# A change to a kernel

A Trainium2 kernel in raw Bass. Each change is traced through the code before it is run; then its result is given, and at the end why.

## The inputs

From the reference program:

~~~python
D_MODEL = 1024
BATCH = 1
SEQ = 256
DEPTH = 2
GRID_W = 64
CTX_LEN = 256
N_MIXERS = 4
DIFF_MIXER = 0
NA_MIXER = 1
GQA_MIXER = 2
CONV_MIXER = 3
HEAD_DIM = 64
ATTN_SCALE = HEAD_DIM ** -0.5
DIFF_HEADS = D_MODEL // (2 * HEAD_DIM)
NA_HEADS = D_MODEL // HEAD_DIM
NA_WR = 8
NA_WC = 16
NA_QC = 16
NA_KC = NA_QC + NA_WC
GQA_Q_HEADS = D_MODEL // HEAD_DIM
GQA_KV_HEADS = 4
GQA_GROUP = GQA_Q_HEADS // GQA_KV_HEADS
ROPE_THETA = 10000.0
Q_BLOCK = 128
CONV_WIDTH = 3
N_EXPERTS = 16
N_GROUPS = 4
GROUP_SIZE = N_EXPERTS // N_GROUPS
GROUP_SCORE_TOPK = 2
TOPK_GROUPS = 1
TOP_K = 2
EXPERT_FF = 512
NORM_EPS = 1e-6
NEG_INF = -1e30
kernel_name = 'hybrid_interleaved_diffusion_trunk_shared_router_moe'
_drawn_inputs = setup_inputs
def setup_inputs(seed: int = 0) -> dict:
    key = jax.random.key(seed)
    keys = iter(jax.random.split(key, 64))
    def nrm(shape, scale):
        return jax.random.normal(next(keys), shape, jnp.float32) * scale
    def gain(shape):
        return 1.0 + nrm(shape, 0.02)
    n_a, n_b, n_c, n_d = (len(range(m, DEPTH, N_MIXERS)) for m in range(N_MIXERS))
    d = D_MODEL
    fan = d ** -0.5
    return {
        'x': nrm((BATCH, SEQ, d), 1.0),
        'c': nrm((BATCH, d), 1.0),
        'ctx': nrm((BATCH, CTX_LEN, d), 1.0),
        'c_ctx': nrm((d,), 1.0),
        'ada_w': nrm((DEPTH, d, 6 * d), 0.5 * fan),
        'ada_b': nrm((DEPTH, 6 * d), 0.02),
        'norm1_g': gain((DEPTH, d)),
        'norm2_g': gain((DEPTH, d)),
        'final_norm_g': gain((d,)),
        'diff_w_qkv': nrm((n_a, d, 3 * d), fan),
        'diff_w_o': nrm((n_a, d, d), fan),
        'diff_lambda_q1': nrm((n_a, HEAD_DIM), 0.1),
        'diff_lambda_k1': nrm((n_a, HEAD_DIM), 0.1),
        'diff_lambda_q2': nrm((n_a, HEAD_DIM), 0.1),
        'diff_lambda_k2': nrm((n_a, HEAD_DIM), 0.1),
        'diff_subln_g': gain((n_a, 2 * HEAD_DIM)),
        'na_w_qkv': nrm((n_b, d, 3 * d), fan),
        'na_w_o': nrm((n_b, d, d), fan),
        'na_rpb': nrm((n_b, NA_HEADS, 2 * NA_WR - 1, 2 * NA_WC - 1), 0.1),
        'gqa_w_qkv': nrm((n_c, d, (GQA_Q_HEADS + 2 * GQA_KV_HEADS) * HEAD_DIM), fan),
        'gqa_w_o': nrm((n_c, GQA_Q_HEADS * HEAD_DIM, d), fan),
        'gqa_q_norm_g': gain((n_c, HEAD_DIM)),
        'gqa_k_norm_g': gain((n_c, HEAD_DIM)),
        'conv_w_in': nrm((n_d, d, 3 * d), fan),
        'conv_w': nrm((n_d, CONV_WIDTH, d), CONV_WIDTH ** -0.5),
        'conv_w_out': nrm((n_d, d, d), fan),
        'router_w': nrm((d, N_EXPERTS), fan),
        'router_bias': nrm((N_EXPERTS,), 0.01),
        'moe_w_gate': nrm((DEPTH, N_EXPERTS, d, EXPERT_FF), fan),
        'moe_w_up': nrm((DEPTH, N_EXPERTS, d, EXPERT_FF), fan),
        'moe_w_down': nrm((DEPTH, N_EXPERTS, EXPERT_FF, d), EXPERT_FF ** -0.5),
    }
def setup_inputs(seed=0):
    import zlib
    import numpy as np
    out = dict(_drawn_inputs(seed))
    spreads = {}
    factors = {'final_norm_g': 9.164, 'diff_subln_g': 3.757, 'na_rpb': 25.848}
    for name, (base, spread) in spreads.items():
        noise = np.random.default_rng([zlib.crc32(name.encode()), seed]).standard_normal(out[name].shape)
        drawn = base * np.exp(spread * noise) if base else spread * noise
        out[name] = jnp.asarray(drawn.astype(out[name].dtype))
    for name, factor in factors.items():
        out[name] = (out[name] * factor).astype(out[name].dtype)
    return out
~~~

## The kernel

This version passes the check below. Parts that the changes do not touch are left out, as marked.

~~~python
import math
from contextlib import ExitStack
import numpy as np
import concourse.bass as bass
from concourse import mybir
F32 = mybir.dt.float32
F32R = mybir.dt.float32r
I32 = mybir.dt.int32
ALU = mybir.AluOpType
ACT = mybir.ActivationFunctionType
X_AXIS = mybir.AxisListType.X
P = 128
D = 1024
KC = D // P
SEQ = 256
CTX = 256
LAYERS = 2
TILES = (SEQ + CTX) // P
CTX_TILES = CTX // P
GRID_W = 64
GRID_H = SEQ // GRID_W
HD = 64
SCALE = HD ** -0.5
EPS = 1e-6
DIFF_HEADS = D // (2 * HD)
NA_HEADS = D // HD
NA_WR, NA_WC = 8, 16
RPB_H, RPB_W = 2 * NA_WR - 1, 2 * NA_WC - 1
ROPE_THETA = 10000.0
LAMBDA_INIT = 0.8 - 0.6 * math.exp(-0.3 * 0)
N_EXP, N_GRP = 16, 4
GRP = N_EXP // N_GRP
FF = 512
STRIP = 512
NEG = 1e30
NO_ROW = 100000
SLOTS = 64
GROUPS = P // SLOTS
MAX_BLOCKS = N_EXP + (2 * (SEQ + CTX) - N_EXP) // SLOTS
BLK_COLS = MAX_BLOCKS + 1
LIMITS = 2 * (SEQ + CTX) // SLOTS // 2
TILES_OF = [list(range(TILES)), list(range(CTX_TILES, TILES))]
CONST_PARTS = [("ident", P), ("mirror", P), ("before", P), ("slot", SLOTS), ("half", 1), ("limit", LIMITS), ("block", BLK_COLS), ("rev_expert", N_EXP),
# ... lines 44 to 49 left out
CONST_COLS = _at
VEC_ROWS = {"c_ctx": (0, 8), "c": (8, 16), "norm1": (16, 32), "norm2": (32, 48), "subln": (48, 49)}
N_VEC = 49
def constants():
    t = np.zeros((P, CONST_COLS), np.float32)
    def put(name, a):
        lo, hi = CONST_AT[name]
        t[:, lo:hi] = a
# ... lines 58 to 83 left out
def build_trunk(nc, x, c, ctx, c_ctx, ada_w, ada_b, norm1_g, norm2_g, final_norm_g, diff_w_qkv, diff_w_o,
# ... lines 85 to 87 left out
    with ExitStack() as stack:
        def sb(name, shape, dt=F32):
            return stack.enter_context(nc.sbuf_tensor(name, shape, dt))
        def sem(name):
            return stack.enter_context(nc.semaphore(name))
        with ExitStack() as shared:
            def part(name, shape):
                return shared.enter_context(nc.sbuf_tensor(name, shape, F32R))
# ... lines 96 to 106 left out
        with nc.sbuf_tensor("expert_sets", [P, 2, 3, KC * STRIP], F32) as expert_sets:
# ... lines 108 to 115 left out
        qT = sb("qT", [P, KC, TILES * P])
        kT = sb("kT", [P, KC, TILES * P])
        bias = sb("bias", [P, NA_HEADS, 6, GRID_W])
# ... lines 119 to 128 left out
        att = sb("att", [P, 4, 8])
# ... lines 130 to 135 left out
        ps = stack.enter_context(nc.psum_tensor("ps", [P, 8, 512], F32))
        vec_rows = val[:, 1, 0:P]
        adab_rows = val[:, 2, 0:P]
        lam_in = val[:, 3, 0:4 * HD].rearrange("p (a b) -> p a b", b=HD)
        NORM_AT = {"1 of 0": 0, "sub": TILES, "2 of 0": TILES + 1, "1 of 1": 2 * TILES + 1, "2 of 1": 3 * TILES + 1}
        def norm_step(name):
            return NORM_AT[name] + 1
        def squares(name):
            return NORM_AT[name] + (name == "1 of 0")
        FG = FF // GROUPS
        DG = D // GROUPS
        blk_in = qT[:, 0, :]
        blk_inT = qT[:, 1, :].rearrange("p (k t) -> p k t", t=P)
        blk_silu = qT[:, 2, 0:FG]
        blk_act = qT[:, 3, 0:FG]
        blk_actT = qT[:, 4, 0:FG].rearrange("p (k t) -> p k t", t=P)
        blk_out = kT[:, 0, :]
        q_odd0 = bias[:].rearrange("p h r c -> p (h r c)")[:, 0:KC * TILES * P].rearrange("p (k t) -> p k t", k=KC)
        last_gate0 = [bias[:].rearrange("p h r c -> p (h r c)")[:, s * D:(s + 1) * D] for s in range(2)]
        oh_slot = kT[:, 2, :].rearrange("p (q s) -> p q s", s=SLOTS)
        oh_blk = kT[:, 3:5, :].rearrange("p a b -> p (a b)").rearrange("p (i q s) -> p i q s", i=2, s=BLK_COLS)
        above = kT[:, 4, :]
        rt = kT[:, 5:7, :].rearrange("p a b -> p (a b)").rearrange("p (i w) -> p i w", w=TILES * N_EXP)
        slot_tab = rt[:, 0, 0:2 * BLK_COLS]
        ones = kT[:, 1, 0:P]
        h_dram = [nc.dram_tensor(f"h_rows_{l}", [TILES * P, D], F32).ap() for l in range(LAYERS)]
        y_dram = [nc.dram_tensor(f"expert_rows_{l}", [2 * TILES * P, D], F32).ap() for l in range(LAYERS)]
        mod_dram = [nc.dram_tensor(f"mod_rows_{l}", [96, P], F32) for l in range(LAYERS)]
        def const(name, n=None):
            lo, hi = CONST_AT[name]
            return cst[:, lo:hi]
# ... lines 167 to 175 left out
        s_set = sem("fills_done")
# ... lines 177 to 181 left out
        s_v = sem("vector_steps")
# ... lines 183 to 202 left out
        s_qc = [sem(f"qk_turned_copied_{l}") for l in range(LAYERS)]
        s_sc = [sem(f"scores_{l}") for l in range(LAYERS)]
        s_nm = [sem(f"maxima_{l}") for l in range(LAYERS)]
        s_ex = [sem(f"exps_{l}") for l in range(LAYERS)]
# ... lines 207 to 253 left out
        QKV = [diff_w_qkv, na_w_qkv]
        WO = [diff_w_o, na_w_o]
        ADA, ADA_QKV, ADA_ATT, ATT_STEP = 12, 4, 16, 3
# ... lines 257 to 264 left out
            def add(kind, j, entry, slot=None):
                global_slot = (plan_l[-1][4] + 1) % 3 if plan_l else slot_of_next
                index[kind, j] = len(plan_l)
                plan_l.append(entry + (global_slot if slot is None else slot,))
            def add_ada(a, slot=None):
                add("ada", a, (ada_w[a // ADA], a % ADA, s_ada, a + 1), slot)
            def add_qkv(g, slot=None):
                last = max(n for n, (gg, _) in enumerate(jobs) if gg == g)
                add("qkv", g, (QKV[l][0], g, s_qm[l], last + 1), slot)
# ... lines 274 to 293 left out
        def strip(l, j):
            return ring[:, strips[l][j][4]]
        def before_in_slot(l, slot, j):
            return max((i for i in range(j) if strips[l][i][4] == slot), default=None)
        def expert_slot(l, w):
            return (strips[l][-1][4] + 1 + w) % 3
        def expert_strip(l, w, which):
            return expert_sets[:, which, expert_slot(l, w), :].rearrange("p (k n) -> p k n", n=D if w == 2 else STRIP)
        def wait_strip(eng, l, j):
            slot = strips[l][j][4]
            eng.wait_ge(s_ld[l][slot], 16 * sum(entry[4] == slot for entry in strips[l][:j + 1]))
# ... lines 305 to 309 left out
        HALF_STRIPS = 2 * (6 + 2)
        HALF_INPUTS = [4 + 2 * len(t) for t in TILES_OF]
        def split_wo(eng, l, j):
            st = at[l]["wo", j]
            for half in range(2):
                ks = slice(half * KC // 2, (half + 1) * KC // 2)
                if eng is nc.scalar:
                    wait_strip(eng, l, st)
                    eng.wait_ge(s_sc[l], len(units[l]))
                    eng.copy(wo_high[:, j, ks], strip(l, st)[:, ks]).then_inc(s_whi, 1)
                else:
                    eng.wait_ge(s_whi, HALF_STRIPS * l + 12 + 2 * j + half + 1)
                    eng.tensor_tensor(w_low[:, strips[l][st][4], ks], strip(l, st)[:, ks], wo_high[:, j, ks],
                                      ALU.subtract).then_inc(s_wlo, 1)
        def split_out(eng, l, m):
            t = TILES_OF[l][m]
            for half in range(2):
                ks, cols = slice(half * KC // 2, (half + 1) * KC // 2), slice(t * P, (t + 1) * P)
                if eng is nc.scalar:
                    eng.wait_ge(s_oc[l], 2 * m + half + 1)
                    if m >= 2:
                        eng.wait_ge(s_wm[l], 2 * (m - 1))
                    eng.copy(o_high[:, m % 2, ks], hT[:, ks, cols]).then_inc(s_xhi, 1)
                else:
                    eng.wait_ge(s_xhi, sum(HALF_INPUTS[:l]) + 4 + 2 * m + half + 1)
                    eng.tensor_tensor(x_low[:, ks, cols], hT[:, ks, cols], o_high[:, m % 2, ks],
                                      ALU.subtract).then_inc(s_xlo, 1)
        def split_weights(eng, l, p, half):
# ... lines 338 to 342 left out
            if eng is nc.scalar:
# ... lines 344 to 348 left out
                elif p > 1:
                    first = [pos[0] for pos in qkv_pos[l]].index(p - 1)
                    eng.wait_ge(s_qm[l], first)
                eng.copy(high, strip(l, st)[:, ks]).then_inc(s_whi, 1)
            else:
                eng.wait_ge(s_whi, number + 1)
                eng.tensor_tensor(w_low[:, strips[l][st][4], ks], strip(l, st)[:, ks], high,
                                  ALU.subtract).then_inc(s_wlo, 1)
        def split_inputs(eng, l, s, half):
            ks, cols = slice(half * KC // 2, (half + 1) * KC // 2), slice(s * CTX, s * CTX + (CTX, SEQ)[s])
            number = sum(HALF_INPUTS[:l]) + 2 * s + half
            if eng is nc.scalar:
                for copied in (s_heA, s_heD):
                    eng.wait_ge(copied[l], s * KC // 2 + (half + 1) * KC // 4)
                eng.copy(x_high[:, ks, cols], hT[:, ks, cols]).then_inc(s_xhi, 1)
            else:
                eng.wait_ge(s_xhi, number + 1)
                eng.tensor_tensor(x_low[:, ks, cols], hT[:, ks, cols], x_high[:, ks, cols],
                                  ALU.subtract).then_inc(s_xlo, 1)
        STREAM_BANKS = [(0, 1, 2, 3), (2, 3, 6, 7)]
        def stream_in(eng, l, s):
            for half in range(2):
                j = 2 * half + (eng is nc.vector)
                eng.wait_ge(s_ht[l][s], j + 1)
                for c in range(2):
# ... lines 374 to 377 left out
                    if eng is nc.scalar:
                        eng.activation(dst, src, ACT.Identity, bias=shift, scale=scale).then_inc(s_heA[l], 1)
                    else:
                        eng.tensor_scalar(dst, src, scale, shift, ALU.mult, ALU.add).then_inc(s_heD[l], 1)
# ... lines 382 to 397 left out
        N_QK = [sum(i is not None for i in qk_index[l]) for l in range(LAYERS)]
        units = [[(t, h) for t in TILES_OF[0] for h in range(DIFF_HEADS)],
                 [(t, h) for t in TILES_OF[1] for h in range(NA_HEADS)]]
        def mod_banks(a):
            return (6, 7) if a < ADA_ATT else (6, 6)
        def mod_part(a):
            return bias[:].rearrange("p h r c -> p (h r c)")[:, KC * TILES * P:KC * TILES * P + STRIP]
        def key_tiles(t):
            return CTX_TILES if t < CTX_TILES else TILES
        NT = [len(t) for t in TILES_OF]
        HALF = D // 2
        VECTOR_LOADS = 7
        LATE_LOADS = 6
        block = stack.enter_context(nc.Block())
        @block.sync
        def _(sp):
            def small(dst, src):
                sp.dma_start(dst, src).then_inc(s_small, 16)
# ... lines 416 to 422 left out
            def load_strip(l, j):
                src, g, _, _, slot = strips[l][j]
                last = before_in_slot(l, slot, j)
                if last is not None:
                    _, _, used, value, _ = strips[l][last]
                    sp.wait_ge(used, value)
                sp.dma_start(strip(l, j), src.rearrange("(k p) n -> p k n", p=P)[:, :, g * STRIP:(g + 1) * STRIP]) \
                    .then_inc(s_ld[l][slot], 16)
            for j in range(2):
                load_strip(0, j)
            sp.dma_start(resid[:, 0:CTX_TILES], ctx.rearrange("a (t p) d -> p (a t) d", p=P)).then_inc(s_x, 16)
            sp.dma_start(resid[:, CTX_TILES:TILES], x.rearrange("a (t p) d -> p (a t) d", p=P)).then_inc(s_x, 16)
            load_strip(0, 2)
            for i, v in enumerate((diff_lambda_q1, diff_lambda_k1, diff_lambda_q2, diff_lambda_k2)):
                sp.dma_start(lam_in[:, i, :], v.broadcast_to([P, HD])).then_inc(s_late, 16)
            sp.dma_start(rbias[:], router_bias.partition_broadcast(P)).then_inc(s_late, 16)
            sp.dma_start(rw[:], router_w.rearrange("(k p) e -> p k e", p=P)).then_inc(s_late, 16)
            def load_rows(l, targets):
                for dst, piece, s in targets:
                    src = bass.AP(mod_dram[l], (piece * KC * 2 + s) * P, [[0, P], [2 * P, KC], [1, P]])
                    sp.dma_start(dst.rearrange("p (k n) -> p k n", n=P), src).then_inc(s_rows, 16)
# ... lines 444 to 453 left out
            def store_h(l, tiles):
                for n in tiles:
                    sp.wait_ge(s_h[l], n + 1)
                    sp.dma_start(h_dram[l][n * P:(n + 1) * P, :], tokm[:, TILES_OF[l][n]]).then_inc(s_hst[l], 16)
            def expert_weights(l, w, e, which):
                w_dram = (moe_w_gate, moe_w_up, moe_w_down)[w][l].rearrange("e (k p) n -> e p k n", p=P)
                sp.dma_start(expert_strip(l, w, which), w_dram[bass.ds(e, 1)].rearrange("a p k n -> p (a k) n")) \
                    .then_inc(m_wl[l][w], 16)
            def first_expert(l, ws):
                for w in ws:
                    _, _, used, value, _ = strips[l][before_in_slot(l, expert_slot(l, w), len(strips[l]))]
                    sp.wait_ge(used, value)
                    expert_weights(l, w, 0, 1)
# ... lines 467 to 491 left out
            def load_expert_rows(l, n):
                sp.wait_ge(m_sc[l], n * 16 + 32)
                for m, t in enumerate(TILES_OF[l]):
                    if m >= 2:
                        sp.wait_ge(s_cb[l], m - 1)
                    for k in range(2):
                        src = y_dram[l][k * TILES * P + m * P:k * TILES * P + (m + 1) * P, :]
                        sp.dma_start(val[:, 2 * (m % 2) + k], src).then_inc(s_yl[l][m % 2], 16)
            sp.wait_ge(s_modR, 2)
            sp.dma_start(mod_dram[1].ap(), mod_rows[:]).then_inc(s_modD, 16)
            sp.wait_ge(s_sc[0], len(units[0]))
            load_rows(0, [(last_gate0[s], 5, s) for s in range(2)])
            first_expert(0, (0,))
# ... lines 505 to 514 left out
            for par in range(2):
                for h in range(NA_HEADS):
                    src = bass.AP(na_rpb.tensor, h * RPB_H * RPB_W + (NA_WR - 1 - 2 - par) * RPB_W + NA_WC - GRID_W,
                                  [[1, GRID_W], [RPB_W, 6], [1, GRID_W]])
                    sp.dma_start(bias[par * GRID_W:(par + 1) * GRID_W, h], src).then_inc(s_bias, 16)
            for j in range(3, len(strips[1])):
                load_strip(1, j)
# ... lines 522 to 535 left out
        def _(pool):
            def in_turn():
                pool.sem_inc(s_turn, 1)
            fills = [0]
            def fill(dst, value):
                fills[0] += 1
                pool.memset(dst, value).then_inc(s_set, 1)
                pool.wait_ge(s_set, fills[0])
            fill(cond[:], 0.0)
            fill(qT[HD:P], 0.0)
            fill(q_odd0[0:HD], 0.0)
            for l in range(LAYERS):
                pool.wait_ge(s_wm[l], 2 * NT[l])
                fill(ones, 1.0)
                h_rows = h_dram[l][0:NT[l] * P].rearrange("n (g f) -> (n g) f", g=GROUPS)
                made = y_dram[l].rearrange("n (g f) -> (n g) f", g=GROUPS)
                pool.memset(blk_in, 0.0).then_inc(m_ix[l], 1)
                pool.wait_ge(m_ix[l], 1)
                pool.wait_ge(s_idx[l], 1)
                n = pool.value_load(plan[0:1, N_EXP:], min_val=1, max_val=MAX_BLOCKS)
# ... lines 556 to 589 left out
                in_turn()
                pool.indirect_dma_start(made, bass.IndirectOffsetOnAxis(ap=scatter_idx[:], axis=0), blk_out, None,
                                        bounds_check=last_made, oob_is_err=False).then_inc(m_sc[l], 16)
                if l == 0:
                    pool.wait_ge(m_dn[0], n + 1)
                    pool.wait_ge(m_xt[0], n + 1)
                    pool.wait_ge(m_xc[0], n + 1)
                    pool.wait_ge(m_ga[0], n * 16 + 16)
                    in_turn()
                    fill(qT[0:HD, :, 0:CTX], 0.0)
                    fill(qT[HD:P, :, CTX:], 0.0)
                    pool.wait_ge(s_small, 16 * VECTOR_LOADS)
                    pool.wait_ge(s_bias, 16 * 2 * NA_HEADS)
                    table = bias[:].rearrange("p h r c -> p (h r) c")
                    valid = const("valid").unsqueeze(1).to_broadcast([P, NA_HEADS * 6, GRID_W])
                    invalid = const("invalid").unsqueeze(1).to_broadcast([P, NA_HEADS * 6, GRID_W])
                    pool.tensor_tensor(table, table, valid, ALU.mult).then_inc(s_bias_done, 1)
                    pool.wait_ge(s_bias_done, 1)
                    pool.tensor_tensor(table, table, invalid, ALU.add).then_inc(s_bias_done, 1)
        @block.scalar
        def _(act):
            def square_rows(t, src, dst):
                act.activation(dst, src, ACT.Square, accum_out=stat[:, 0, t:t + 1]).then_inc(s_sq, 1)
            act.wait_ge(s_vec, 1)
            act.wait_ge(s_set, 1)
            for s in range(2):
                act.activation(cond[:, :, s], vec[:, 8 * s:8 * s + 8], ACT.Silu).then_inc(s_cond, 1)
            def copy_mod(a):
                act.wait_ge(s_ada, a + 1)
                if a >= 1:
                    act.wait_ge(s_adt, a)
                act.copy(mod_part(a), ps[:, mod_banks(a)[0]]).then_inc(s_adc, 1)
            def norm1(l, t):
                square_rows(t, resid[:, t], tokm[:, t])
                act.wait_ge(s_ms, norm_step(f"1 of {l}") + t)
                act.activation(stat[:, 2, t:t + 1], stat[:, 1, t:t + 1], ACT.Sqrt).then_inc(s_rt, 1)
            def weigh_first(l, m):
                act.wait_ge(s_yl[l][m % 2], 32 * (m // 2 + 1))
                y1 = val[:, 2 * (m % 2)]
                act.activation(y1, y1, ACT.Copy, scale=wts[:, 0, m:m + 1]).then_inc(s_w1[l], 1)
# ... lines 630 to 636 left out
            for l in range(LAYERS):
# ... lines 638 to 646 left out
                else:
                    for m in range(CTX_TILES, TILES):
                        weigh_first(0, m)
                    for t in range(CTX_TILES, TILES):
                        act.wait_ge(s_cb[0], t + 1)
                        norm1(1, t)
                def copy_turned(m, g, t):
                    act.wait_ge(s_qt[l], m + 1)
                    src = ps[:, 4 + m % 2].rearrange("p (k t) -> p k t", t=P)
                    kk = slice(4 * (g % 2), 4 * (g % 2) + 4)
                    if g >= 2:
                        act.copy(kT[:, kk, t * P:(t + 1) * P], src).then_inc(s_qc[l], 1)
                        return
                    if l == 1 and m == N_QK[1] - 4:
                        act.wait_ge(s_set, 6)
                    act.copy(qT[0:HD, kk, t * P:(t + 1) * P], src[0:HD])
                    odd, t0 = (q_odd0, t) if l == 0 else (qT, t - CTX_TILES)
                    act.copy(odd[HD:P, kk, t0 * P:(t0 + 1) * P], src[HD:P]).then_inc(s_qc[l], 1)
                last = None
                for n, (g, t) in enumerate(qkv_jobs[l]):
                    pos, job, is_last = qkv_pos[l][n]
                    if l == 1 and n == CTX_TILES:
                        stream_in(act, 1, 1)
                    if pos < 5 and job == (2 if pos == 0 else 1):
                        split_weights(act, l, pos + 1, 0)
                    if pos < 5 and is_last:
                        split_weights(act, l, pos + 1, 1)
                    if qkv_copy[l][n][0] == "act":
# ... lines 675 to 691 left out
                if l == 0:
                    def exps(u):
                        t, h = units[0][u]
                        nk = key_tiles(t) * P
                        act.wait_ge(s_nm[0], u + 1)
                        if u >= 3:
                            act.wait_ge(s_pt[0], u - 2)
                        for cc in range(2):
                            act.activation(hT[:, 2 * (u % 3) + cc, 0:nk], ps[:, 2 * (u % 2) + cc, 0:nk], ACT.Exp,
                                           bias=att[:, u % 3, cc:cc + 1],
                                           accum_out=att[:, u % 3, 4 + cc:5 + cc]).then_inc(s_ex[0], 1)
                    def copy_probs(u):
                        t, h = units[0][u]
                        nk = key_tiles(t) * P
                        act.wait_ge(s_pt[0], u + 1)
                        if u >= 2:
                            act.wait_ge(s_pv[0], u - 1)
                        act.copy(hT[:, 6 + u % 2, 0:nk], ps[:, (4, 7)[u % 2], 0:nk]).then_inc(s_pc[0], 1)
                    def copy_out(u):
                        t, h = units[0][u]
                        act.wait_ge(s_pv[0], u + 1)
                        act.activation(ps[:, 5, 2 * HD:4 * HD], ps[:, 5, 0:2 * HD], ACT.Square,
                                       accum_out=stat[:, 0, 8 * t + h:8 * t + h + 1]).then_inc(s_hs, 1)
                        act.copy(tokm[:, t, h * 2 * HD:(h + 1) * 2 * HD], ps[:, 5, 0:2 * HD]).then_inc(s_oe[0], 1)
                    U = len(units[0])
                    for u in range(U + 3):
# ... lines 718 to 727 left out
                else:
                    def copy_probs1(u):
                        act.wait_ge(s_pt[1], u + 1)
                        if u >= 2:
                            act.wait_ge(s_pv[1], u - 1)
                        act.copy(hT[:, 4 + u % 2], ps[:, (4, 7)[u % 2]]).then_inc(s_pc[1], 1)
                    U = len(units[1])
                    for u, (t, h) in enumerate(units[1]):
# ... lines 736 to 738 left out
                        act.activation(hT[:, u % 4], ps[:, u % 4], ACT.Exp, bias=att[:, u % 4, 0:1],
                                       accum_out=att[:, u % 4, 2:3]).then_inc(s_ex[1], 1)
                        if u >= 2:
                            copy_probs1(u - 2)
                    copy_probs1(U - 2)
                    copy_probs1(U - 1)
                def turned_out(m):
                    t = TILES_OF[l][m]
                    if l == 0 and m == 0:
                        act.wait_ge(s_lam, 3)
                    for hf in range(2):
                        act.wait_ge(s_ot[l], 2 * m + hf + 1)
                        dst = hT[:, 4 * hf:4 * hf + 4, t * P:(t + 1) * P]
                        src = ps[:, 4 + hf].rearrange("p (k t) -> p k t", t=P)
                        if l == 0:
                            act.activation(dst, src, ACT.Copy, scale=subln[:, 0:1]).then_inc(s_oc[l], 1)
                        else:
                            act.copy(dst, src).then_inc(s_oc[l], 1)
                def norm2(m):
                    t = TILES_OF[l][m]
                    act.wait_ge(s_we[l], 2 * m + 2)
                    act.wait_ge(s_ot[l], 2 * m + 2)
                    square_rows(t, resid[:, t], tokm[:, t])
                    act.wait_ge(s_ms, norm_step(f"2 of {l}") + m)
                    act.activation(stat[:, 2, t:t + 1], stat[:, 1, t:t + 1], ACT.Sqrt).then_inc(s_rt, 1)
                def turned_h(m):
                    t = TILES_OF[l][m]
                    act.wait_ge(s_h2t[l], 2 * m + 1)
                    act.copy(hT[:, 0:4, t * P:(t + 1) * P],
                             ps[:, 2].rearrange("p (k t) -> p k t", t=P)).then_inc(s_h2A[l], 1)
# ... lines 769 to 785 left out
                def block_inT():
                    act.copy(blk_inT, ps[:, 2].rearrange("p (k t) -> p k t", t=P)).then_inc(m_xc[l], 1)
                act.wait_ge(m_xt[l], 1)
                block_inT()
# ... lines 790 to 810 left out
        def _(dve):
            steps = [0]
            def step(ins):
                steps[0] += 1
                ins.then_inc(s_v, 1)
                dve.wait_ge(s_v, steps[0])
            def sync(ins, s, counts={}):
                counts[s.name] = counts.get(s.name, 0) + 1
                ins.then_inc(s, 1)
                dve.wait_ge(s, counts[s.name])
# ... lines 821 to 825 left out
            def mean_square(dst, src, n):
                return ts(dst, src, 1.0 / n, EPS, ALU.mult, ALU.add)
            def sum_mod(a):
                dve.wait_ge(s_adt, a + 1)
                part = ps[:, mod_banks(a)[1]].rearrange("p (c q s) -> p c s q", q=4, s=32)[:, :, 0:2, :]
                j = a % ADA
                sync(dve.tensor_reduce(mod[:, a // ADA, 4 * j:4 * j + 4], part, X_AXIS, ALU.add), s_adr)
            def modulation(l, first, last):
                cols = slice(first * KC, last * KC)
                b = adab[:, 48 * l + first * KC:48 * l + last * KC].unsqueeze(2).to_broadcast([P, (last - first) * KC, 2])
                step(tt(mod[:, l, cols], mod[:, l, cols], b, ALU.add))
                for piece, gain in ((1, 16), (4, 32)):
                    if first <= piece < last:
                        g = vec[:, gain + 8 * l:gain + 8 * l + 8].unsqueeze(2).to_broadcast([P, KC, 2])
                        m = mod[:, l, piece * KC:(piece + 1) * KC]
                        step(stt(m, m, 1.0, g, ALU.add, ALU.mult))
                dve.sem_inc(s_mod, 1)
            def modulation_rows(l):
                dve.wait_ge(s_modT, l + 1)
                if l == 1:
                    dve.wait_ge(s_modD, 16)
                dve.tensor_copy(mod_rows[:], ps[0:96, 6, 0:P]).then_inc(s_modR, 1)
            def norm1(l, t):
                dve.wait_ge(s_sq, squares(f"1 of {l}") + t)
                sync(mean_square(stat[:, 1, t:t + 1], stat[:, 0, t:t + 1], D), s_ms)
                dve.wait_ge(s_rt, norm_step(f"1 of {l}") + t)
                step(dve.reciprocal(stat[:, 3, t:t + 1], stat[:, 2, t:t + 1]))
                ts(tokm[:, t], resid[:, t], stat[:, 3, t:t + 1], None, ALU.mult).then_inc(s_xn[l], 1)
            def row(l, piece, t):
                s = int(t >= CTX_TILES)
                if l == 0 and piece == 3:
                    return last_gate0[s]
                return rows[:, 2 * piece + s if l == 0 else piece]
            def add_experts(l, m):
                t = TILES_OF[l][m]
                dve.wait_ge(s_w1[l], m + 1)
                y1, y2 = val[:, 2 * (m % 2)], val[:, 2 * (m % 2) + 1]
                step(stt(y1, y2, wts[:, 1, m:m + 1], y1, ALU.mult, ALU.add))
                step(tt(y1, y1, row(l, 3, t), ALU.mult))
                sync(tt(resid[:, t], resid[:, t], y1, ALU.add), s_cb[l])
            for l in range(LAYERS):
# ... lines 867 to 924 left out
                if l == 0:
                    sum_mod(ADA_ATT - 1)
                    def maxima(u):
                        t, h = units[0][u]
                        nk = key_tiles(t) * P
                        dve.wait_ge(s_sc[0], u + 1)
                        if u >= 3:
                            dve.wait_ge(s_ex[0], 2 * (u - 2))
                        dve.tensor_reduce(att[:, u % 3, 0:2], ps[:, 2 * (u % 2):2 * (u % 2) + 2, 0:nk], X_AXIS, ALU.max,
                                          negate=True).then_inc(s_nm[0], 1)
                    def probs(u):
                        t, h = units[0][u]
                        nk = key_tiles(t) * P
                        a = att[:, u % 3]
                        dve.wait_ge(s_ex[0], 2 * u + 2)
                        step(dve.reciprocal(a[:, 6:8], a[:, 4:6]))
                        p0, p1 = hT[:, 2 * (u % 3), 0:nk], hT[:, 2 * (u % 3) + 1, 0:nk]
                        step(ts(p1, p1, a[:, 7:8], lam[:, 5:6], ALU.mult, ALU.mult))
                        stt(p0, p0, a[:, 6:7], p1, ALU.mult, ALU.add).then_inc(s_pr, 1)
                    U = len(units[0])
# ... lines 945 to 956 left out
                    dve.wait_ge(s_oe[0], U)
                    sync(mean_square(stat[:, 1], stat[:, 0], 2 * HD), s_ms)
                    dve.wait_ge(s_rt, norm_step("sub"))
                    step(dve.reciprocal(stat[:, 3], stat[:, 2]))
                    def normalise_heads(m):
                        o = tokm[:, m].rearrange("p (h d) -> p h d", d=2 * HD)
                        r = stat[:, 3, 8 * m:8 * m + 8].unsqueeze(2).to_broadcast([P, DIFF_HEADS, 2 * HD])
                        tt(o, o, r, ALU.mult).then_inc(s_on, 1)
                    normalise_heads(0)
                else:
                    dve.wait_ge(s_bias_done, 2)
                    def scale_out(u):
                        t, h = units[1][u]
                        step(dve.reciprocal(att[:, u % 4, 3:4], att[:, u % 4, 2:3]))
                        dve.wait_ge(s_pv[1], u + 1)
                        ts(tokm[:, t, h * HD:(h + 1) * HD], ps[:, 5 + u % 2, 0:HD], att[:, u % 4, 3:4], None,
                           ALU.mult).then_inc(s_oe[1], 1)
                    for u, (t, h) in enumerate(units[1]):
                        a = att[:, u % 4]
                        lo = 2 - 2 * (t - CTX_TILES)
                        dve.wait_ge(s_sc[1], u + 1)
                        loc = ps[:, u % 4, CTX:CTX + SEQ]
                        step(tt(loc, loc, bias[:, h, lo:lo + GRID_H].rearrange("p r c -> p (r c)"), ALU.add))
                        dve.tensor_reduce(a[:, 0:1], ps[:, u % 4], X_AXIS, ALU.max, negate=True).then_inc(s_nm[1], 1)
                        if u >= 3:
                            scale_out(u - 3)
                    for u in range(len(units[1]) - 3, len(units[1])):
                        scale_out(u)
                split_wo(dve, l, 0)
# ... lines 986 to 996 left out
                def add_out(m, hf):
                    t = TILES_OF[l][m]
                    j = 2 * m + hf
                    cols = slice(hf * HALF, (hf + 1) * HALF)
                    dve.wait_ge(s_wm[l], j + 1)
                    step(tt(val[:, 0, cols], ps[:, j % 2], row(l, 0, t)[:, cols], ALU.mult))
                    sync(tt(resid[:, t, cols], resid[:, t, cols], val[:, 0, cols], ALU.add), s_we[l])
                def norm2(m):
                    t = TILES_OF[l][m]
                    dve.wait_ge(s_sq, squares(f"2 of {l}") + m)
                    sync(mean_square(stat[:, 1, t:t + 1], stat[:, 0, t:t + 1], D), s_ms)
                    dve.wait_ge(s_rt, norm_step(f"2 of {l}") + m)
                    step(dve.reciprocal(stat[:, 3, t:t + 1], stat[:, 2, t:t + 1]))
                    step(stt(tokm[:, t], resid[:, t], stat[:, 3, t:t + 1], row(l, 2, t), ALU.mult, ALU.mult))
                    sync(tt(tokm[:, t], tokm[:, t], row(l, 1, t), ALU.add), s_h[l])
                def turned_h(m):
                    t = TILES_OF[l][m]
                    dve.wait_ge(s_h2t[l], 2 * m + 2)
                    dve.tensor_copy(hT[:, 4:8, t * P:(t + 1) * P],
                                    ps[:, 3].rearrange("p (k t) -> p k t", t=P)).then_inc(s_h2D[l], 1)
# ... lines 1017 to 1025 left out
                def r3(i, a=nt, b=N_EXP, off=0):
                    return rt[:, i, off:off + a * b].rearrange("p (a b) -> p a b", b=b)
# ... lines 1028 to 1042 left out
                def first_best(dst, src, rev, a, b, tmp):
                    mx = rt[:, 15, 0:a]
                    step(dve.tensor_reduce(mx, src, X_AXIS, ALU.max))
                    step(tt(tmp, src, mx.unsqueeze(2).to_broadcast([P, a, b]), ALU.is_equal))
                    step(tt(tmp, tmp, rev.unsqueeze(1).to_broadcast([P, a, b]), ALU.mult))
                    step(dve.tensor_reduce(mx, tmp, X_AXIS, ALU.max))
                    step(tt(dst, tmp, mx.unsqueeze(2).to_broadcast([P, a, b]), ALU.is_equal))
# ... lines 1050 to 1067 left out
                def count_limits(dst, src, first, op):
                    last = NT[l] * P // SLOTS
                    c, b = src.shape[-1], last - first
                    lim = cst[:, limits + first:limits + last].unsqueeze(1).to_broadcast([P, c, b])
                    tmp = above[:, 0:c * b].rearrange("p (a b) -> p a b", b=b)
                    step(tt(tmp, src.unsqueeze(2).to_broadcast([P, c, b]), lim, op))
                    step(dve.tensor_reduce(dst, tmp, X_AXIS, ALU.add))
# ... lines 1075 to 1087 left out
                Q = 2 * nt
# ... lines 1089 to 1135 left out
        def _(pe):
            def turn(dst, src, rows_n=P):
                return pe.transpose(dst, src, ident[0:rows_n, 0:rows_n])
            def turn_mirrored(dst, src):
                return pe.matmul(dst, src, const("mirror"), start=True, stop=True)
# ... lines 1141 to 1144 left out
            pe.wait_ge(s_v, 2)
            pe.wait_ge(s_set, 1)
            def mod_products(a):
                wait_strip(pe, 0, at[0]["ada", a])
                if a >= 1:
                    pe.wait_ge(s_adc, a)
                    pe.wait_ge(s_adr, a)
                if a == ADA:
                    pe.wait_ge(s_modR, 1)
                for k in range(KC):
                    q = 32 * (k % 4)
                    mm = pe.matmul(ps[q:q + 32, mod_banks(a)[0], :], cond[:, k, :], strip(0, at[0]["ada", a])[:, k, :],
                                   start=(k < 4), stop=(k >= 4), skip_group_check=True)
                mm.then_inc(s_ada, 1)
            def mod_turn(a):
                pe.wait_ge(s_adc, a + 1)
                for k in range(4):
                    mm = turn(ps[:, mod_banks(a)[1], k * P:(k + 1) * P], mod_part(a)[:, k * P:(k + 1) * P])
                mm.then_inc(s_adt, 1)
            def modulation_rows(l):
                pe.wait_ge(s_mod, l + 2)
                turn(ps[0:96, 6, 0:P], mod[:, l].rearrange("p j s -> p (j s)")).then_inc(s_modT, 1)
# ... lines 1167 to 1169 left out
            for l in range(LAYERS):
                def turn_stream(s):
                    pe.wait_ge(s_xn[l], CTX_TILES * (s + 1))
                    if s == 1:
                        for copied in (s_heA, s_heD):
# ... lines 1175 to 1183 left out
                def turn_qk(n):
                    m = qk_index[l][n]
                    _, copied, value = qkv_copy[l][n]
                    pe.wait_ge(copied, value)
                    if m >= 2:
                        pe.wait_ge(s_qc[l], m - 1)
                    mirrored = l == 1 and qkv_jobs[l][n][0] < 2
                    for k in range(4):
                        mm = (turn_mirrored if mirrored else turn)(ps[:, 4 + m % 2, k * P:(k + 1) * P],
                                  tokm[:, 0, (m % 2) * STRIP + k * P:(m % 2) * STRIP + (k + 1) * P])
                    mm.then_inc(s_qt[l], 1)
                for n, (g, t) in enumerate(qkv_jobs[l]):
# ... lines 1196 to 1208 left out
                    for k in range(KC):
                        half = k // (KC // 2)
                        if k % (KC // 2) == 0:
                            if pos == 0:
                                pe.wait_ge(s_xlo, sum(HALF_INPUTS[:l]) + 2 * (t // CTX_TILES) + half + 1)
                            if job == 0:
                                pe.wait_ge(s_wlo, half_strip + half + 1)
# ... lines 1216 to 1233 left out
                                modulation_rows(0)
                            mod_products(a)
                        else:
                            mod_turn(a)
                if qk_index[l][-1] is not None:
                    turn_qk(len(qkv_jobs[l]) - 1)
                pe.wait_ge(s_qc[l], N_QK[l])
                for _, copied, value in qkv_copy[l][-2:]:
                    pe.wait_ge(copied, value)
                pe.wait_ge(s_set, (3, 6)[l])
                if l == 0:
                    def scores(u):
                        t, h = units[0][u]
                        nk = key_tiles(t) * P
                        if u >= 2:
                            pe.wait_ge(s_ex[0], 2 * (u - 1))
                        for cc in range(2):
                            mm = pe.matmul(ps[:, 2 * (u % 2) + cc, 0:nk], (qT, q_odd0)[cc][:, h, t * P:(t + 1) * P],
                                           kT[:, h, 0:nk], start=True, stop=True)
                        mm.then_inc(s_sc[0], 1)
                    def turn_probs(u):
                        t, h = units[0][u]
                        pe.wait_ge(s_pr, u + 1)
                        if u >= 2:
                            pe.wait_ge(s_pc[0], u - 1)
                        for k in range(key_tiles(t)):
                            mm = turn(ps[:, (4, 7)[u % 2], k * P:(k + 1) * P], hT[:, 2 * (u % 3), k * P:(k + 1) * P])
                        mm.then_inc(s_pt[0], 1)
                    def attend(u):
                        t, h = units[0][u]
                        nk = key_tiles(t)
                        pe.wait_ge(s_pc[0], u + 1)
                        if u >= 1:
                            pe.wait_ge(s_oe[0], u)
                        for k in range(nk):
                            mm = pe.matmul(ps[:, 5, 0:2 * HD], hT[:, 6 + u % 2, k * P:(k + 1) * P],
                                           val[:, k, h * 2 * HD:(h + 1) * 2 * HD], start=(k == 0), stop=(k == nk - 1))
                        mm.then_inc(s_pv[0], 1)
                    U = len(units[0])
                    for u in range(U + 3):
                        if u < U:
                            scores(u)
                        if u % ATT_STEP == 0 and u // ATT_STEP < 2 * ADA - ADA_ATT:
                            mod_products(ADA_ATT + u // ATT_STEP)
                        if 2 <= u < U + 2:
                            turn_probs(u - 2)
                        if u >= 3:
                            attend(u - 3)
                        if u % ATT_STEP == 1 and u // ATT_STEP < 2 * ADA - ADA_ATT:
                            a = ADA_ATT + u // ATT_STEP
                            mod_turn(a)
                            if a == 2 * ADA - 1:
                                modulation_rows(1)
                else:
                    def scores1(u):
                        t, h = units[1][u]
                        if u >= 4:
                            pe.wait_ge(s_ex[1], u - 3)
                        t0 = t - CTX_TILES * (h % 2)
                        pe.matmul(ps[:, u % 4], qT[:, h // 2, t0 * P:(t0 + 1) * P], kT[:, h // 2, :],
                                  start=True, stop=True).then_inc(s_sc[1], 1)
                    def turn_probs1(u):
                        pe.wait_ge(s_ex[1], u + 1)
                        if u >= 2:
                            pe.wait_ge(s_pc[1], u - 1)
                        for k in range(TILES):
                            mm = turn(ps[:, (4, 7)[u % 2], k * P:(k + 1) * P], hT[:, u % 4, k * P:(k + 1) * P])
                        mm.then_inc(s_pt[1], 1)
                    def attend1(u):
                        t, h = units[1][u]
                        pe.wait_ge(s_pc[1], u + 1)
                        if u >= 2:
                            pe.wait_ge(s_oe[1], u - 1)
                        for k in range(TILES):
                            mm = pe.matmul(ps[:, 5 + u % 2, 0:HD], hT[:, 4 + u % 2, k * P:(k + 1) * P],
                                           val[:, k, h * HD:(h + 1) * HD], start=(k == 0), stop=(k == TILES - 1))
                        mm.then_inc(s_pv[1], 1)
                    U = len(units[1])
                    for u in range(U + 3):
                        if u < U:
                            scores1(u)
                        if 2 <= u < U + 2:
                            turn_probs1(u - 2)
                        if u >= 3:
                            attend1(u - 3)
                def turn_out(m):
                    t = TILES_OF[l][m]
                    if l == 0:
                        pe.wait_ge(s_on, m + 1)
                    elif m == 0:
                        pe.wait_ge(s_oe[1], len(units[1]))
                    for hf in range(2):
                        if m >= 1:
# ... lines 1327 to 1349 left out
                def logits(m):
                    t = TILES_OF[l][m]
                    pe.wait_ge(s_h[l], m + 1)
                    for hf in range(2):
                        if m >= 1:
                            pe.wait_ge((s_h2A, s_h2D)[hf][l], m)
                        for k in range(4):
                            mm = turn(ps[:, 2 + hf, k * P:(k + 1) * P], tokm[:, t, (4 * hf + k) * P:(4 * hf + k + 1) * P])
                        mm.then_inc(s_h2t[l], 1)
                    pe.wait_ge(s_h2A[l], m + 1)
                    pe.wait_ge(s_h2D[l], m + 1)
                    if l == 0 and m == 0:
                        pe.wait_ge(s_late, 16 * LATE_LOADS)
                        pe.wait_ge(s_modR, 2)
                    for k in range(KC):
                        mm = pe.matmul(ps[:, 6, m * N_EXP:(m + 1) * N_EXP], hT[:, k, t * P:(t + 1) * P], rw[:, k, :],
                                       start=(k == 0), stop=(k == KC - 1))
                    mm.then_inc(s_lg[l], 1)
                turn_out(0)
                for m in range(NT[l]):
                    if m + 1 < NT[l]:
                        turn_out(m + 1)
                    project_out(m)
                    if m >= 1:
                        logits(m - 1)
                logits(NT[l] - 1)
                pe.wait_ge(s_set, (4, 7)[l])
                pe.wait_ge(s_oc[l], 2 * NT[l])
                pe.wait_ge(s_ch[l], 1)
                nt = NT[l]
                w = nt * N_EXP
                both = rt[:, 10:12, :].rearrange("p i w -> p (i w)")
                pe.matmul(ps[:, 4, 0:w + N_EXP], const("before"), both[:, 0:w + N_EXP], start=True, stop=False)
                for j in range(nt):
                    later = both[:, j * N_EXP:(j + 1) * N_EXP].unsqueeze(1).to_broadcast([P, nt - j, N_EXP])
                    mm = pe.matmul(ps[:, 4, (j + 1) * N_EXP:w + N_EXP].rearrange("p (a b) -> p a b", b=N_EXP), ones, later,
# ... lines 1386 to 1388 left out
                for q in range(2 * nt):
                    for g in range(GROUPS):
                        mm = pe.matmul(ps[g * SLOTS:(g + 1) * SLOTS, 4, P:P + 2 * BLK_COLS].rearrange("p (i s) -> p i s", i=2),
                                       oh_slot[:, q], oh_blk[:, :, q], start=(q == 0), stop=(q == 2 * nt - 1),
                                       skip_group_check=True)
                mm.then_inc(s_tab[l], 1)
                def turn_block(gathered):
                    pe.wait_ge(m_ga[l], gathered)
                    for k in range(DG // P):
                        mm = turn(ps[:, 2, k * P:(k + 1) * P], blk_in[:, k * P:(k + 1) * P])
                    mm.then_inc(m_xt[l], 1)
                def block_products(bank, n_out, lhs_T, n_chunks, weights):
                    for k in range(n_chunks):
                        g_in, c = k // (n_chunks // GROUPS), k % (n_chunks // GROUPS)
                        for g in range(GROUPS):
                            mm = pe.matmul(ps[g * SLOTS:(g + 1) * SLOTS, bank, 0:n_out],
                                           lhs_T[:, c, g_in * SLOTS:(g_in + 1) * SLOTS],
                                           weights[:, k, g * n_out:(g + 1) * n_out],
                                           start=(k == 0), stop=(k == n_chunks - 1), skip_group_check=True)
                    return mm
# ... lines 1409 to 1438 left out
_INS = ["x", "c", "ctx", "c_ctx", "ada_w", "ada_b", "norm1_g", "norm2_g", "final_norm_g", "diff_w_qkv", "diff_w_o",
        "diff_lambda_q1", "diff_lambda_k1", "diff_lambda_q2", "diff_lambda_k2", "diff_subln_g",
        "na_w_qkv", "na_w_o", "na_rpb", "router_w", "router_bias", "moe_w_gate", "moe_w_up", "moe_w_down"]
def kernel(**inputs):
# ... lines 1443 to 1446 left out
    for name in _INS + ["consts"]:
        a = constants() if name == "consts" else np.ascontiguousarray(inputs[name])
        arrays[f"in_{name}_dram"] = a
        args.append(nc.dram_tensor(f"in_{name}_dram", a.shape, mybir.dt.from_np(a.dtype), kind="ExternalInput").ap())
    out = nc.dram_tensor("out_dram", (1, SEQ, D), F32, kind="ExternalOutput").ap()
# ... lines 1452 to 1455 left out
~~~

## The check

Each version is built for the chip and then run in the instruction-level simulator with its race detector on. The run must end, and the outputs must be finite and agree with the reference within bounds. A version can fail by a data race, a semaphore race, a deadlock, NaN or inf, wrong values, a read of memory that it has not written, or a refusal by the build. The simulator fills memory that was never written with NaN and refuses most reads of bytes that still belong to an earlier tile. The race detector takes semaphore waits and drains, with what follows from them, as order. Queue order serves between TensorE's matmuls and transposes, except in the row-tile case below; on another engine it does not order a compute instruction's write after an earlier compute instruction's read, whatever the distance. It also counts as data races, when nothing orders them, two engines on one PSUM bank and 32-partition quadrant, reads included; two matmuls from different row tiles of one tiling mode into one bank and quadrant; and two Pool instructions in which different Q7 cores both read or both write the same 16 partitions, the cores being counted from each operand's start partition. A wait on an engine's compute instruction covers its earlier compute instructions. Most reads of SBUF or PSUM bytes last written under another tensor's name are refused, padding included.

## Change 1, to the kernel above

~~~diff
--- before.py
+++ after.py
@@ -150,7 +150,6 @@
         blk_act = qT[:, 3, 0:FG]
         blk_actT = qT[:, 4, 0:FG].rearrange("p (k t) -> p k t", t=P)
         blk_out = kT[:, 0, :]
-        q_odd0 = bias[:].rearrange("p h r c -> p (h r c)")[:, 0:KC * TILES * P].rearrange("p (k t) -> p k t", k=KC)
         last_gate0 = [bias[:].rearrange("p h r c -> p (h r c)")[:, s * D:(s + 1) * D] for s in range(2)]
         oh_slot = kT[:, 2, :].rearrange("p (q s) -> p q s", s=SLOTS)
         oh_blk = kT[:, 3:5, :].rearrange("p a b -> p (a b)").rearrange("p (i q s) -> p i q s", i=2, s=BLK_COLS)
@@ -542,8 +541,6 @@
                 pool.memset(dst, value).then_inc(s_set, 1)
                 pool.wait_ge(s_set, fills[0])
             fill(cond[:], 0.0)
-            fill(qT[HD:P], 0.0)
-            fill(q_odd0[0:HD], 0.0)
             for l in range(LAYERS):
                 pool.wait_ge(s_wm[l], 2 * NT[l])
                 fill(ones, 1.0)
@@ -596,8 +593,6 @@
                     pool.wait_ge(m_xc[0], n + 1)
                     pool.wait_ge(m_ga[0], n * 16 + 16)
                     in_turn()
-                    fill(qT[0:HD, :, 0:CTX], 0.0)
-                    fill(qT[HD:P, :, CTX:], 0.0)
                     pool.wait_ge(s_small, 16 * VECTOR_LOADS)
                     pool.wait_ge(s_bias, 16 * 2 * NA_HEADS)
                     table = bias[:].rearrange("p h r c -> p (h r) c")
@@ -657,11 +652,7 @@
                     if g >= 2:
                         act.copy(kT[:, kk, t * P:(t + 1) * P], src).then_inc(s_qc[l], 1)
                         return
-                    if l == 1 and m == N_QK[1] - 4:
-                        act.wait_ge(s_set, 6)
-                    act.copy(qT[0:HD, kk, t * P:(t + 1) * P], src[0:HD])
-                    odd, t0 = (q_odd0, t) if l == 0 else (qT, t - CTX_TILES)
-                    act.copy(odd[HD:P, kk, t0 * P:(t0 + 1) * P], src[HD:P]).then_inc(s_qc[l], 1)
+                    act.copy(qT[:, kk, t * P:(t + 1) * P], src).then_inc(s_qc[l], 1)
                 last = None
                 for n, (g, t) in enumerate(qkv_jobs[l]):
                     pos, job, is_last = qkv_pos[l][n]
@@ -1240,7 +1231,6 @@
                 pe.wait_ge(s_qc[l], N_QK[l])
                 for _, copied, value in qkv_copy[l][-2:]:
                     pe.wait_ge(copied, value)
-                pe.wait_ge(s_set, (3, 6)[l])
                 if l == 0:
                     def scores(u):
                         t, h = units[0][u]
@@ -1248,8 +1238,9 @@
                         if u >= 2:
                             pe.wait_ge(s_ex[0], 2 * (u - 1))
                         for cc in range(2):
-                            mm = pe.matmul(ps[:, 2 * (u % 2) + cc, 0:nk], (qT, q_odd0)[cc][:, h, t * P:(t + 1) * P],
-                                           kT[:, h, 0:nk], start=True, stop=True)
+                            dims = slice(cc * HD, (cc + 1) * HD)
+                            mm = pe.matmul(ps[:, 2 * (u % 2) + cc, 0:nk], qT[dims, h, t * P:(t + 1) * P],
+                                           kT[dims, h, 0:nk], start=True, stop=True)
                         mm.then_inc(s_sc[0], 1)
                     def turn_probs(u):
                         t, h = units[0][u]
@@ -1285,13 +1276,14 @@
                             if a == 2 * ADA - 1:
                                 modulation_rows(1)
                 else:
-                    def scores1(u):
-                        t, h = units[1][u]
-                        if u >= 4:
-                            pe.wait_ge(s_ex[1], u - 3)
-                        t0 = t - CTX_TILES * (h % 2)
-                        pe.matmul(ps[:, u % 4], qT[:, h // 2, t0 * P:(t0 + 1) * P], kT[:, h // 2, :],
-                                  start=True, stop=True).then_inc(s_sc[1], 1)
+                    def scores1(pair):
+                        if pair >= 4:
+                            pe.wait_ge(s_ex[1], pair - 2)
+                        for u in (pair, pair + 1):
+                            t, h = units[1][u]
+                            dims = slice(h % 2 * HD, (h % 2 + 1) * HD)
+                            pe.matmul(ps[:, u % 4], qT[dims, h // 2, t * P:(t + 1) * P], kT[dims, h // 2, :],
+                                      start=True, stop=True).then_inc(s_sc[1], 1)
                     def turn_probs1(u):
                         pe.wait_ge(s_ex[1], u + 1)
                         if u >= 2:
@@ -1310,7 +1302,7 @@
                         mm.then_inc(s_pv[1], 1)
                     U = len(units[1])
                     for u in range(U + 3):
-                        if u < U:
+                        if u < U and u % 2 == 0:
                             scores1(u)
                         if 2 <= u < U + 2:
                             turn_probs1(u - 2)
@@ -1373,7 +1365,7 @@
                     if m >= 1:
                         logits(m - 1)
                 logits(NT[l] - 1)
-                pe.wait_ge(s_set, (4, 7)[l])
+                pe.wait_ge(s_set, l + 2)
                 pe.wait_ge(s_oc[l], 2 * NT[l])
                 pe.wait_ge(s_ch[l], 1)
                 nt = NT[l]
~~~

### Trace

1. The hunks, in order.
 - Hunk 1 drops the name `q_odd0`, a view of `bias` columns 0 to 4095.
 - Hunk 2 drops the fills of `qT[HD:P]` and `q_odd0[0:HD]`, two increments of `s_set`.
 - Hunk 3 drops Pool's two fills of `qT` after layer 0's experts, two more increments.
 - Hunk 4 makes `copy_turned` one 128-partition copy into `qT`, and drops `act.wait_ge(s_set, 6)`.
 - Hunk 5 drops PE's `wait_ge(s_set, (3, 6)[l])`.
 - Hunk 6 makes layer 0's scores use 64 partitions of `qT` and `kT`, banks `2*(u%2)+cc`.
 - Hunk 7 makes `scores1` take a pair, waiting for `s_ex[1] >= pair - 2`, banks `u%4`.
 - Hunk 8 calls it on even `u` only.
 - Hunk 9 changes the wait before `ones` is used to `l + 2`.

2. `s_set` recounted. Fills now run: `cond` gives 1, `ones` of layer 0 gives 2, `ones` of layer 1 gives 3. `fill` itself waits for `fills[0]`, which counts the same way. The early waits of ACT and PE for 1 still mean `cond`. The new wait is 2 for l=0 and 3 for l=1, exactly the `ones` fills. The old values 4 and 7 minus the two and four removed fills agree. No printed wait asks for more than 3.

3. Are all read bytes of `qT` written, under that name? In layer 0, g is 0 or 1 for q, `kk` covers four chunks each, and t runs over 0 to 3, so all partitions and columns are written. In layer 1, the old condition `m == N_QK[1] - 4` marks the last four jobs as q: two g by tiles 2 and 3. Reads use `t*P` with t in 2 and 3, the columns written by `t * P:(t + 1) * P`. The old shift to `t - CTX_TILES` is gone from writer and reader alike. The zero halves are no longer read.

4. Values. The old even-head product had zeros in partitions 64 to 127, so it summed over 0 to 63 only. The new `dims` for cc=0 or even h is 0:64, and for cc=1 or odd h is 64:128, on both operands. The sums match. `turn_mirrored` multiplies token rows by the mirror matrix, so it permutes columns of the result, not head dims. Head pairing is unaffected.

5. Operand legality. Both operands start at partition 0 or at 64, with K=64, M=128 and N up to 512 fp32, one bank. The Trainium skill, TensorE page, asks that the row position match the SBUF start at 0/32/64/96; both operands agree.

6. Do two row tiles meet in one bank? Layer 0: unit 0 uses bank 0 (rows 0) and bank 1 (rows 64), unit 1 banks 2 and 3, unit 2 banks 0 and 1 again with the same assignment. Layer 1: 16 heads per tile keep u%2 equal to h%2, so banks 0 and 2 take row tile 0 and banks 1 and 3 take row tile 64. u=15 is (2,15) in bank 3, u=16 is (3,0) in bank 0. No bank receives both tiles. Other products in the loops go to banks 4 to 7 with K=128.

7. Completion in layer 0. Only the cc=1 product increments `s_sc[0]`, while `maxima` reads both banks. Does the increment cover the cc=0 product in another row tile? The Trainium skill, TensorE page, says matmuls start and end in program order even when packed, and the check says a wait on an engine's compute instruction covers its earlier compute instructions. It covers. The same statement keeps the two increments of `s_sc[1]` in order, so `s_sc[1] >= u + 1` names unit u.

8. Bank reuse in layer 1. pair=4 writes banks 0 and 1, last used by units 0 and 1; it needs two exps, and waits for 4-2=2. pair=16 writes banks 0 and 1 of units 12 and 13; it needs 14 and waits for 14. pair=30 reuses those of units 26 and 27; it needs 28 and waits for 28. Pair=2 uses banks 2 and 3, last read before layer 1's attention by work covered by PE's unchanged waits on `s_qc` and `qkv_copy`. The exp is the last reader, since DVE's add and max precede it by `s_nm`.

9. Does running one unit ahead break a slot? exp(p+1) overwrites `hT[:, (p+1)%4]`, read last by `turn_probs1(p-3)`. That turn is issued in PE trip p-1, before `scores1(p)` in trip p. The exp follows `s_nm`, hence `s_sc`, which covers it. `att[:, u%4, 2:3]` is rewritten by exp(u); DVE's reader `scale_out(u-4)` ran in DVE trip u-1, and its waited step precedes `s_nm` of u. `att[:, u%4, 0:1]` is rewritten after `s_sc`, which follows exp(u-4). All three slots hold.

10. Deadlock test. PE trip p waits for exp(p-3). That exp needs nm(p-3), and on DVE `scale_out(p-7)`, whose `attend1(p-7)` is in trip p-4. ACT before it has copied unit p-6, turned in trip p-4. For p=4, exp(1) needs only units 0 and 1, scored in trip 0. `attend1(p-3)` in trip p needs copy(p-3), made after exp(p-1), whose scores came in an earlier trip. U=32 is even, so u=30 covers the last two units. No cycle.

11. The removed ACT wait for 6 also put layer 1's q copies after Pool saw `m_dn`, `m_xt`, `m_xc` and `m_ga`. `qT` holds `blk_in`, `blk_inT`, `blk_silu`, `blk_act` and `blk_actT` in layer 0's expert phase. What orders the new 128-partition write after their last use? Before layer 1's q copies ACT runs `weigh_first(0, m)`, waiting for `s_yl`; those loads follow `sp.wait_ge(m_sc[l], n * 16 + 32)`, the last scatter of `blk_out`. That scatter depends on the last block's down product, later on PE than the reads of `blk_inT` and `blk_actT`. The expert loop is partly left out; counts n+1 for gathers, turns, copies and downs show one chain per block. `copy_turned` also waits for `s_qt[1]`, a later PE instruction. The chain likely stands, with some links unprinted.

12. The removed PE wait guarded only the zero fills. PE's `s_qc[l] >= N_QK[l]` now covers all of `qT` and `kT`, with one increment per copy kept. Pool's `memset(blk_in)` in each layer waits for `s_wm`, PE work after all score products.

13. `bias` without `q_odd0`: `last_gate0` loads still wait for all of `s_sc[0]`, `mod_part` begins at column 4096, and the table loads and `s_bias_done` stay. Pool's table product keeps its waits for `s_small`, `s_bias` and its own first step, so losing the fills before it opens nothing.

14. Weighing. No printed line yields a fault. The riskiest new access is the pair's second product into bank `(pair+1)%4`, closed by `pe.wait_ge(s_ex[1], pair - 2)`; next is the q copy over the expert buffers, closed by the `s_yl` chain, with some links unprinted. The forecast is a pass.

Verdict before the run: it passes the check (chance of passing: 88 in 100).

### Result

The version failed with a data race.

~~~text
RaceCondition: Single-core race (core 0)
READ(att) without proper synchronization with prior op WRITE(att) which is Activation instruction #405, but this READ is only synchronized with Activation instructions through #404.
Prior Instruction I-1505 : ACT Activation wait:S[maxima_1]>=1 out=[dt.float32@hT_set:[[4096, 128], [1, 512]], dt.float32@att_set+2:[[32, 128], [1, 1]]] in=[dt.float32@ps_set:[[4096, 128], [1, 512]], dt.float32@att_set:[[32, 128], [1, 1]], 1, 0] func=ActivationFunctionType.Exp  update:S[exps_1]++1
Current Instruction I-2715 : DVE Reciprocal out=[dt.float32@att_set+3:[[32, 128], [1, 1]]] in=[dt.float32@att_set+2:[[32, 128], [1, 1]]]  update:S[vector_steps]++1
~~~

## Trying a fix

DVE's `reciprocal` reads `att_set+2`, unit 0's sum, ordered only through Activation #404; #405, the exp that waited for `maxima_1` >= 1, writes it. `scale_out(0)` runs in DVE trip 3 after `s_sc[1]` >= 4 and waits for `s_pv[1]` only after the reciprocal. Before, `scores1(3)` followed `turn_probs1(0)`, whose wait `s_ex[1]` >= 1 ordered exp(0). Now `if u < U and u % 2 == 0` issues unit 3 in PE trip 2, ahead of that turn. Step 9 checked rewrites of this column, not its first read. Later units hold: `scale_out(u-1)` waits for `attend1(u-1)`, issued after `turn_probs1(u)`. The repair must order exp(u) before the reciprocal; a direct wait there keeps the pairs. Layer 0's `probs` already has one.

~~~diff
--- before.py
+++ after.py
@@ -959,4 +959,5 @@
                     def scale_out(u):
                         t, h = units[1][u]
+                        dve.wait_ge(s_ex[1], u + 1)
                         step(dve.reciprocal(att[:, u % 4, 3:4], att[:, u % 4, 2:3]))
                         dve.wait_ge(s_pv[1], u + 1)
~~~

One exp per unit increments `s_ex[1]`, so u + 1 names the exp that writes the sum. DVE produced `s_nm[1]` of that unit three trips earlier, or before the tail, so the wait adds no cycle. PE already waits for the same counts while later exps follow. What remains is a fault hidden behind this one, likely in left-out lines that leaned on `s_sc[1]`, such as the output projection; the odds still favour a pass. Chance of passing: 88 in 100.

The patched version passed the check.

The run confirms that the added wait ends the reported race and the check found no second fault behind it; the patched version was not run on a chip. It cures the fault and keeps the pairs whole. The wait repeats existing order for units after 0 and gives up only an early reciprocal of unit 0. Moving the printed `s_pv[1]` wait above the reciprocal would also serve. The forecast's "likely in left-out lines" was a guess.

## Why change 1 failed

The check takes semaphore waits, with what follows from them, as order; a count of one engine's work carries another engine's only where a wait stood in front of it. Before the change, PE's wait in the preceding turn supplied that order unasked. On a chip nothing orders the two engines either, so the reciprocal can read the column before unit 0's sum is in it.

The trace in hindsight. Step 9 failed. It asked whether `att[:, u%4, 2:3]` could be overwritten too early by a later exp, and closed that correctly. It did not ask whether the value had been written before its own reader: "DVE's reader `scale_out(u-4)` ran in DVE trip u-1" takes the read as sound. Step 7 established that `s_sc[1] >= u + 1` names unit u, but did not ask what else that count used to carry.

Listing PE's calls for trips 0 to 2 in order, with the wait in front of each, would have shown it. Step 8's bank waits are right in number, but step 8 says nothing of a reader in `att`. Step 14's "No printed line yields a fault" is therefore false.

To carry over. When a producer's instructions are issued earlier in its loop, list each reader that waits on that producer's count, and recheck for every trip, the first ones included, which other engines' results the count used to imply.
